# A change to a kernel

A Trainium2 kernel in Tile. Each change is traced through the code before it is run; then its result is given, and at the end why.

## The inputs

From the reference program:

~~~python
D_MODEL = 1024
BATCH = 1
SEQ = 256
DEPTH = 1
HEAD_DIM = 64
RWKV_HEADS = D_MODEL // HEAD_DIM
RWKV_WIDTH = RWKV_HEADS * HEAD_DIM
DECAY_LORA = 64
AAA_LORA = 64
GATE_LORA = 160
RWKV_COLS = 3 * RWKV_WIDTH + DECAY_LORA + AAA_LORA + GATE_LORA
GN_EPS = 64e-5
ATTN_PAIRS = ((128, 1), (512, 4), (2048, 16))
ATTN_GROUPS = 3
ATTN_HEADS_PER_GROUP = 4
ATTN_HEADS = ATTN_GROUPS * ATTN_HEADS_PER_GROUP
ATTN_WIDTH = ATTN_HEADS * HEAD_DIM
N_BRANCHES = 2
IN_COLS = RWKV_COLS + 3 * ATTN_WIDTH + N_BRANCHES * D_MODEL
D_FF = 2816
RMS_EPS = 1e-6
NEG_INF = -1e30
DEPTH_2 = 2
CTX_LEN = 256
GRID_W = 64
NORM_EPS = 1e-6
ML_HEADS = 4
ML_DK = 256
ML_DV = 256
ML_W = ML_HEADS * ML_DV
ML_CHUNK = 128
DA_HEADS = 8
DA_DH = 64
DA_DV = 2 * DA_DH
DA_QK_W = DA_HEADS * 2 * DA_DH
DA_V_W = DA_HEADS * DA_DV
Q_BLOCK = 128
ROPE_BASE = 10000.0
FN_GROUPS = 4
FN_GC = 256
FN_W = FN_GROUPS * FN_GC
N_BRANCH = 3
D_FF_2 = -(-8 * D_MODEL // (3 * 256)) * 256
D_IN = sum(IN_SPLITS)
def setup_inputs(seed=0):
    out = dict(first_inputs(seed))
    for name, value in second_inputs(seed + 1).items():
        if name != "x":
            out[name + "_2"] = value
    return out
def setup_inputs(seed=0):
    import zlib
    import numpy as np
    out = dict(_drawn_inputs(seed))
    spreads = {}
    factors = {'b_gate': 4.469,
     'rwkv_w2': 8.0,
     'rwkv_a0': 5.036,
     'rwkv_k_k': 2.939,
     'rwkv_ln_b': 8.0,
     'attn_q_norm': 8.0,
     'attn_k_norm': 8.0,
     'norm_g_2': 5.396,
     'ml_head_g_2': 8.0,
     'da_lam_2': 3.852,
     'da_head_g_2': 8.0,
     'final_g_2': 2.789}
    for name, (base, spread) in spreads.items():
        noise = np.random.default_rng([zlib.crc32(name.encode()), seed]).standard_normal(out[name].shape)
        drawn = base * np.exp(spread * noise) if base else spread * noise
        out[name] = __import__('jax').numpy.asarray(drawn.astype(out[name].dtype))
    for name, factor in factors.items():
        out[name] = (out[name] * factor).astype(out[name].dtype)
    return out
~~~

## The kernel

This version passes the check below. Parts that the changes do not touch are left out, as marked.

~~~python
import math
from contextlib import ExitStack
import numpy as np
import concourse.bass as bass
import concourse.tile as tile
from concourse import mybir
from concourse._compat import with_exitstack
F32 = mybir.dt.float32
F32R = mybir.dt.float32r
I32 = mybir.dt.int32
AF = mybir.ActivationFunctionType
ALU = mybir.AluOpType
AX = mybir.AxisListType
PSUM = bass.MemoryType.PSUM
DRAM = bass.MemoryType.DRAM
PLAN = "0000k000aa0000kk0010g010a0111gaa11aaa1aaa111a1aa11aa11a1aa"
P = 128
NQ, NH, NG, NWR, NWS, NS = 21, 16, 4, 4, 3, 2
D = 1024
KD = D // P
D_FF = 2816
FF_PARTS = ((0, 8), (8, 8), (16, 6))
RWKV_COLS = 3360
ATTN_COL = RWKV_COLS
GATE_COL = RWKV_COLS + 3 * 768
U_Q, U_K, U_V, U_O, U_G = 0, 1024, 2048, 3072, 4096
U_DQ, U_DK, U_DV, U_FN, U_GATE = 4112, 5136, 6160, 7184, 8208
ZDEC = -0.5 * math.exp(-0.5)
NEG = -1e30
CONST_COLS = {}
# ... lines 31 to 34 left out
    def put(name, a):
        a = np.asarray(a, f)
        CONST_COLS[name] = (sum(p.shape[1] for p in parts), a.shape[1])
        parts.append(a)
    same = (i[:, None] // 64) == (i[None, :] // 64)
# ... lines 40 to 88 left out
    def __init__(self, b, nk, w=256):
        self.b, self.nk, self.w, self.m, self.parts = b, nk, w, 1024 // w, {}
    def part(self, s, g):
        if (s, g) not in self.parts:
            n = min(self.m, self.nk - self.m * g)
            self.parts[s, g] = (self.b.q([P, n, self.w], F32R, "xh"), self.b.q([P, n, self.w], F32R, "xl"))
        return self.parts[s, g]
    def toks(self, kc, t0, n):
        self.b.need(self, t0, n)
        o = t0 % self.w
        return tuple(x[:, kc % self.m, o:o + n] for x in self.parts[t0 // self.w, kc // self.m])
    def dst(self, kc, n, t):
        o = t * P % self.w
        a = kc % self.m
        return tuple(x[:, a:a + n, o:o + P] for x in self.part(t * P // self.w, kc // self.m))
    def dst_span(self, kc, n, t0, nt):
        a, o = kc % self.m, t0 % self.w
        return tuple(x[:, a:a + n, o:o + nt] for x in self.part(t0 // self.w, kc // self.m))
class Builder:
    def __init__(self, ctx, tc, a):
        self.tc, self.nc, self.a = tc, tc.nc, a
        e = ctx.enter_context
        self.cp = e(tc.tile_pool(name="const", bufs=1))
        self.wp = e(tc.tile_pool(name="weights", bufs=1))
        self.dp = e(tc.tile_pool(name="scratch", bufs=1, space=DRAM))
        self.ph = e(tc.tile_pool(name="work", bufs=1, reuse_waits="tile"))
        self.ps = e(tc.tile_pool(name="psum", bufs=1, space=PSUM, reuse_waits="tile"))
        self.kb = None
        self.side, self.fine, self.rate, self.turn = iter(()), iter(()), 1.5, 0.0
        self.pending, self.credit, self.sums = [], 0, {}
    def identity(self):
        self.ident = self.cp.tile([P, P], F32, name="ident")
        self.nc.sync.dma_start(out=self.ident, in_=self.a["k_base"][:, 0:P])
    def constants(self):
        kb = self.a["k_base"]
        self.kb = self.cp.tile([P, kb.shape[1] - P], F32, name="kbase")
        self.nc.sync.dma_start(out=self.kb, in_=kb[:, P:])
    def c(self, name):
        o, n = CONST_COLS[name]
        return self.kb[:, o - P:o - P + n]
    def inner(self):
        return self.tc.tile_pool(name="inner", bufs=1, reuse_waits="tile")
    def q(self, shape, dt=F32, name="q"):
        return self.ph.tile(shape, dt, tag="q", bufs=NQ, name=name)
    def h(self, shape, dt=F32, name="h"):
        return self.ph.tile(shape, dt, tag="h", bufs=NH, name=name)
    def s(self, n, name, tag=None, bufs=None, dt=F32):
        return self.ph.tile([P, n], dt, tag=tag or name, name=name, bufs=bufs or NS)
    def g(self):
        return self.ps.tile([P, 512], F32, tag="g", bufs=NG, name="g")
    def t(self, name="t"):
        return self.ps.tile([P, 512], F32, tag="t", bufs=8 - NG, name=name)
    def load_row(self, dst, row):
        self.nc.sync.dma_start(out=dst, in_=row.partition_broadcast(P))
    def weights(self, nk, segs, per=2):
# ... lines 144 to 146 left out
        for k0 in range(0, nk, per):
# ... lines 148 to 152 left out
            raw = self.wp.tile([P, per, cols], F32, tag="wr", bufs=NWR, name="wr")
# ... lines 154 to 159 left out
            wh = self.wp.tile([P, per, cols], F32R, tag="wh", bufs=NWS, name="wh")
            wl = self.wp.tile([P, per, cols], F32R, tag="wl", bufs=NWS, name="wl")
# ... lines 162 to 165 left out
    def products(self, acc, xT, nk, part, toks):
        nc = self.nc
        for t, n0, n1 in toks:
            if t not in acc:
                acc[t] = self.g()
            for kc, wh, wl in part:
                xh, xl = xT.toks(kc, t * P, P)
                o_ = acc[t][:, n0:n1]
                nc.tensor.matmul(o_, xh, wh[:, n0:n1], start=(kc == 0), stop=False)
                nc.tensor.matmul(o_, xh, wl[:, n0:n1], start=False, stop=False)
                nc.tensor.matmul(o_, xl, wh[:, n0:n1], start=False, stop=(kc == nk - 1))
    def gemm(self, xT, nk, segs, toks):
        self.aside()
        acc = {}
        for part in self.weights(nk, segs):
            self.products(acc, xT, nk, part, toks)
            self.tick(len(toks))
        return acc
    def gemm_t(self, xT, nk, segs, w):
# ... lines 185 to 187 left out
        per = 512 // w
# ... lines 189 to 195 left out
        for f, t0, ps in turns:
            o = f % per * w + t0
            o_ = acc[f // per][:, o:o + n]
            fs = slice(f * P, (f + 1) * P)
            for kc, wh, wl in (x for part in ps for x in part):
                xh, xl = xT.toks(kc, t0, n)
                nc.tensor.matmul(o_, wh[:, fs], xh, start=(kc == 0), stop=False)
                nc.tensor.matmul(o_, wh[:, fs], xl, start=False, stop=False)
                nc.tensor.matmul(o_, wl[:, fs], xh, start=False, stop=(kc == nk - 1))
        return acc
    def aside(self):
        for _ in range(2):
            next(self.side, None)
    def gemm_groups(self, xT, nk, segs, groups):
        parts = list(self.weights(nk, segs))
        for toks in groups:
            acc = {}
            for part in parts:
                self.products(acc, xT, nk, part, toks)
                self.tick(len(toks))
            yield acc
        self.aside()
    @staticmethod
    def pipeline(items, stages):
        n = len(stages)
        for i in range(len(items) + n - 1):
            for j, stage in enumerate(stages):
                if 0 <= i - j < len(items):
                    stage(items[i - j])
            yield
    def rsqrt(self, m, n, name):
        nc = self.nc
        y = self.s(n, name + "_y")
        w = self.s(n, name + "_w")
        nc.vector.tensor_scalar(out=y.bitcast(I32), in0=m.bitcast(I32), scalar1=-0.5, scalar2=float(0x5F3759DF),
                                op0=ALU.mult, op1=ALU.add)
        for _ in range(3):
            nc.vector.tensor_tensor(out=w, in0=y, in1=y, op=ALU.mult)
            nc.vector.scalar_tensor_tensor(out=w, in0=w, scalar=-0.5, in1=m, op0=ALU.mult, op1=ALU.mult)
            nc.vector.scalar_tensor_tensor(out=y, in0=w, scalar=1.5, in1=y, op0=ALU.add, op1=ALU.mult)
        return y
    def put_split(self, dst, src, scale=None):
        hi, lo = dst
        if scale is None:
            self.nc.scalar.copy(out=hi, in_=src)
            self.nc.vector.tensor_tensor(out=lo, in0=src, in1=hi.bitcast(F32), op=ALU.subtract)
        else:
            self.nc.scalar.activation(out=hi, in_=src, func=AF.Copy, scale=scale)
            self.nc.vector.scalar_tensor_tensor(out=lo, in0=src, scalar=scale, in1=hi.bitcast(F32),
                                                op0=ALU.mult, op1=ALU.subtract)
    def to_split(self, src, n, xT, kc, t):
        for c in range(0, n, 4):
            g = min(4, n - c)
            p = self.t("tr")
            for j in range(g):
                self.nc.tensor.transpose(p[:, j * P:(j + 1) * P], src[:, (c + j) * P:(c + j + 1) * P], self.ident)
            d = 0
            while d < g:
                k = kc + c + d
                m = min(g - d, xT.m - k % xT.m)
                self.put_split(xT.dst(k, m, t), p[:, d * P:(d + m) * P].rearrange("p (k t) -> p k t", t=P))
                d += m
    def first_half(self, t, x):
        nc = self.nc
        a = self.sums[t] = self.s(1, "rn_a", bufs=4)
        nc.scalar.activation(out=self.h([P, 512], F32, "junk"), in_=x[:, 0:512], func=AF.Square, accum_out=a)
        nc.vector.tensor_scalar(out=a, in0=a, scalar1=-0.5 / D, scalar2=-0.5e-6, op0=ALU.mult, op1=ALU.add)
# ... lines 263 to 273 left out
        for _ in range(3):
# ... lines 275 to 277 left out
    def norm_steps(self, xT, t, x, gain, shift):
        nc = self.nc
        hn = self.q([P, D], F32, "hn")
        half = lambda v, c: v[:, c:c + 512]
        if shift is not None:
            nc.vector.tensor_tensor(out=half(hn, 0), in0=half(x, 0), in1=half(gain, 0), op=ALU.mult)
# ... lines 284 to 297 left out
    def later(self, xT, t, *args):
        steps = self.norm_steps(xT, t, *args)
        next(steps)
        self.pending += [(xT, t, steps)] * 2
        self.credit = -3
    def tick(self, n):
        self.credit += n
        while self.pending and self.credit > 0:
            next(self.pending.pop(0)[2])
            self.credit -= 2
    def need(self, xT, t0, n):
        while any(x is xT and t0 <= t * P < t0 + n for x, t, _ in self.pending):
            next(self.pending.pop(0)[2])
    def ffn(self, X, xT, groups, w_in, w_out, scale, gates, nxt):
        nc = self.nc
        toks = [t for g in groups for t in g]
        whole = lambda g, n: [(t, 0, n) for t in g]
        res = self.updates(X, scale, gates)
        w = xT.w
        per = 512 // w
        for k0, kn in FF_PARTS:
            aT = SplitT(self, kn, w)
            c = 0
            while c < kn * P:
# ... lines 322 to 324 left out
                if c0 == 0:
# ... lines 326 to 329 left out
                    U = self.gemm(xT, KD, [up], whole(toks, n))
# ... lines 331 to 335 left out
                if n * per == 512:
                    sg = [self.silu_part(g) for g in self.gemm_t(xT, KD, [gate], w)]
                    U = self.gemm_t(xT, KD, [up], w)
                else:
                    G = self.gemm_t(xT, KD, [gate, up], w)
                    U = G[len(G) // 2:]
# ... lines 342 to 346 left out
            W = [[(w_out, k0 * P, c * 512, 512)] for c in range(2)]
# ... lines 348 to 352 left out
    def updates(self, X, scale, gates):
        def res(g, c, Y):
            sl = slice(c * 512, (c + 1) * 512)
            for t in g:
                self.residual(X[t][:, sl], Y[t], scale, None if gates is None else gates[t // 2][:, sl])
        return res
    def normed(self, X, rows, w=256):
        xT = SplitT(self, KD, w)
        def done(g):
            for t in g:
                self.later(xT, t, X[t], *rows[t // 2])
        return xT, done
    def outgoing(self, X, xT, nk, W, groups, res, done):
        whole = lambda g: [(t, 0, 512) for t in g]
        def begin(g):
            for t in g:
                self.first_half(t, X[t])
# ... lines 370 to 383 left out
    def silu_part(self, p):
        n = p.shape[1]
        th = self.h([P, n], F32, "th")
        self.nc.scalar.activation(out=th, in_=p, func=AF.Tanh, scale=0.5)
        self.nc.vector.scalar_tensor_tensor(out=th, in0=th, scalar=1.0, in1=p, op0=ALU.add, op1=ALU.mult)
        return th
    def residual(self, x, y, scale, gate):
        nc = self.nc
        if gate is None:
            nc.vector.scalar_tensor_tensor(out=x, in0=y, scalar=scale, in1=x, op0=ALU.mult, op1=ALU.add)
        else:
            w = self.h([P, 512], F32, "rs")
            nc.vector.scalar_tensor_tensor(out=w, in0=y, scalar=scale, in1=gate, op0=ALU.mult, op1=ALU.mult)
            nc.vector.tensor_tensor(out=x, in0=x, in1=w, op=ALU.add)
    def shift(self, acc, n, mu, pr, pv):
        nc = self.nc
        for t in range(2):
            nc.scalar.copy(out=pr[:, t, :], in_=acc[t][:, :n])
        nc.gpsimd.memset(pv[0:1, 0, :], 0.0)
        nc.sync.dma_start(out=pv[1:113, :, :], in_=pr[0:112, :, :])
        nc.sync.dma_start(out=pv[113:P, :, :], in_=pr[112:P - 1, :, :])
        nc.sync.dma_start(out=pv[0:1, 1, :], in_=pr[P - 1:P, 0, :])
        nc.vector.tensor_tensor(out=pv, in0=pv, in1=pr, op=ALU.subtract)
        nc.vector.tensor_tensor(out=pv, in0=pv, in1=mu[:, None, :].to_broadcast([P, 2, n]), op=ALU.mult)
        nc.vector.tensor_tensor(out=pr, in0=pr, in1=pv, op=ALU.add)
    def mu_row(self, c0, n):
        m = self.h([P, n], F32, "mu")
        self.load_row(m, self.a["rwkv_mu"][0, c0:c0 + n])
        return m
# ... lines 413 to 438 left out
    def rwkv_keys(self, xT, hh, st):
        for c0, name in ((1024, "k"), (0, "r"), (2048, "v")):
            acc = self.gemm(xT, KD, [(self.a["w_in"][0], 0, c0 + hh * 512, 512)], [(0, 0, 512), (1, 0, 512)])
            st[name] = self.q([P, 2, 512], F32, "pr")
            pv = self.q([P, 2, 512], F32, "pv")
            self.shift(acc, 512, self.mu_row(c0 + hh * 512, 512), st[name], pv)
            yield
    def rwkv_prep(self, hh, st):
        nc, a = self.nc, self.a
        hs = slice(hh * 512, (hh + 1) * 512)
        bc2 = lambda r: r[:, None, :].to_broadcast([P, 2, 512])
        v16 = lambda x: x.rearrange("p t (h k) -> p (t h) k", k=64)
        def row(name, ap):
            r = self.h([P, 512], F32, name)
            self.load_row(r, ap)
            return r
# ... lines 455 to 499 left out
        XA = [self.q([P, 2, 512], F32, "XA") for _ in range(2)]
# ... lines 501 to 520 left out
        GB = self.ip.tile([P, 2, 2, 4, 2, 192], F32, tag="GB", bufs=1, name="GB")
        WV = [self.q([P, 2, 8, 64], F32, "WV") for _ in range(2)]
        for t in range(2):
            for c in range(2):
                own, opp = slice(64 * c, 64 * c + 64), slice(64 * (1 - c), 64 * (1 - c) + 64)
                nc.sync.dma_start(out=WV[t][opp, c, :, :], in_=v[own, t, :].rearrange("p (h k) -> p h k", k=64))
                for par in range(2):
                    sl = slice(64, 128) if par == 0 else slice(128, 192)
                    pick = lambda x: x[own, t, :].rearrange("p (a b k) -> p a b k", b=2, k=64)[:, :, par, :]
                    nc.sync.dma_start(out=GB[own, t, par, :, c, sl], in_=pick(bt))
                    nc.sync.dma_start(out=GB[opp, t, par, :, c, sl], in_=pick(kt))
        AR, BK = [], []
        for t in range(2):
# ... lines 534 to 547 left out
            BK.append(bk)
        st.update(v=v, XA=XA, WV=WV, GB=GB, AR=AR, BK=BK, eC=eC, bon=bon)
        yield
    def rwkv_half(self, hh, st, yT):
        yield from self.rwkv_prep(hh, st)
        yield from self.rwkv_solve(hh, st, yT)
    def rwkv_solve(self, hh, st, yT):
        nc, a = self.nc, self.a
        hs = slice(hh * 512, (hh + 1) * 512)
        bc2 = lambda r: r[:, None, :].to_broadcast([P, 2, 512])
        v16 = lambda x: x.rearrange("p t (h k) -> p (t h) k", k=64)
        def row(name, ap):
            r = self.h([P, 512], F32, name)
            self.load_row(r, ap)
            return r
        v, XA, WV, GB, AR, BK, eC, bon = (st[x] for x in ("v", "XA", "WV", "GB", "AR", "BK", "eC", "bon"))
        gm = self.c("gmask")
        for t in range(2):
            for par in range(2):
                rows = slice(64 * par, 64 * par + 64)
                for pp in range(2):
                    p = self.t("gr")
                    for e in range(4):
                        pair, c = 2 * pp + e // 2, e % 2
                        nc.tensor.matmul(p[:, e * P:(e + 1) * P], BK[t][rows, pair, c].rearrange("p s k -> p (s k)"),
                                         AR[t][rows, pair, c].rearrange("p s k -> p (s k)"), start=True, stop=True)
                    pv_ = p.rearrange("p (a c s k) -> p a c s k", a=2, c=2, s=2)
                    r_sl = slice(128, 192) if par == 0 else slice(64, 128)
                    mb = lambda o: gm[:, None, None, o:o + 64].to_broadcast([P, 2, 2, 64])
                    nc.vector.tensor_tensor(out=GB[:, t, par, 2 * pp:2 * pp + 2, :, 0:64], in0=pv_[:, :, :, 0, :],
                                            in1=mb(0), op=ALU.mult)
                    nc.vector.tensor_tensor(out=GB[:, t, par, 2 * pp:2 * pp + 2, :, r_sl], in0=pv_[:, :, :, 1, :],
                                            in1=mb(64), op=ALU.mult)
        GBf = GB.rearrange("p t a b c k -> p (t a b) c k")
        yield
        FS = self.q([P, 32, 32], F32, "FS")
        T = self.h([P, 32, 16], F32, "T")
        for c in range(2):
            for i in range(2):
                o = 64 * c + 32 * i
                src = GBf[o:o + 32, :, c, 32 * i:32 * i + 32].rearrange("p e t -> p t e")
                nc.vector.transpose(out=FS[o:o + 32].rearrange("p t (e z) -> p t e z", z=2),
                                    in_=src[:, :, :, None].to_broadcast([32, 32, 16, 2]))
        nc.sync.dma_start(out=T.rearrange("p t m -> p (t m)"), in_=a["k_fsi"])
        for s_ in range(31):
# ... lines 593 to 595 left out
            pr_ = self.ip.tile([P, 256], F32, tag="fsp", name="fsp", bufs=2)
# ... lines 597 to 601 left out
        TB = self.h([P, 16, 32], F32, "TB")
        TT = self.q([P, 16, 64], F32, "TT")
# ... lines 604 to 612 left out
        for c in range(2):
            b0, b1 = slice(64 * c, 64 * c + 32), slice(64 * c + 32, 64 * c + 64)
            for e in range(16):
                nc.tensor.matmul(pq[b1, e * 32:(e + 1) * 32], GBf[b0, e, c, 32:64], TB[b0, e, :], start=True, stop=True)
            nc.scalar.copy(out=qs[b1].rearrange("p e j -> p (e j)"), in_=pq[b1, :])
        for c in range(2):
# ... lines 619 to 629 left out
        O = self.q([P, 2, 8, 64], F32, "O")
        def norm(t):
# ... lines 632 to 644 left out
            nc.vector.tensor_tensor(out=O2, in0=O2, in1=v[:, t, :], op=ALU.add)
            ts = slice(t * P, (t + 1) * P)
            pg = self.t("pg")
            nc.tensor.matmul(pg, self.lg[:, 0, ts], g2, start=True, stop=False)
            nc.tensor.matmul(pg, self.lg[0:32, 1, ts], g2b, start=False, stop=True)
            nc.vector.tensor_tensor(out=O2, in0=O2, in1=pg, op=ALU.mult)
        def turn(t):
            self.to_split(O[:, t].rearrange("p h k -> p (h k)"), 4, yT, hh * 4, t)
        S = None
        idn = self.ident
        for t in range(2):
            par_i = lambda h: (h % 2, h // 2)
            eidx = lambda h: t * 8 + (h % 2) * 4 + h // 2
            p1 = self.t("p1")
            for h in range(8):
                for c in range(2):
                    own, opp = slice(64 * c, 64 * c + 64), slice(64 * (1 - c), 64 * (1 - c) + 64)
                    nc.tensor.matmul(p1[own, h * 64:(h + 1) * 64], GBf[opp, eidx(h), c, 0:64], WV[t][opp, c, h, :],
                                     start=True, stop=True)
            nc.vector.tensor_copy(out=XA[t][:, 1, :], in_=p1)
            Ta = self.h([P, 8, 64], F32, "Ta")
            for hq in range(2):
                p2 = self.t("p2")
                for h4 in range(4):
                    h = hq * 4 + h4
                    for c in range(2):
                        own = slice(64 * c, 64 * c + 64)
                        nc.tensor.matmul(p2[own, h4 * P:(h4 + 1) * P], TT[own, eidx(h), :],
                                         XA[t][own, :, h * 64:(h + 1) * 64], start=True, stop=True)
                p2v = p2.rearrange("p (h s k) -> p h s k", h=4, s=2)
                nc.scalar.copy(out=Ta[:, hq * 4:hq * 4 + 4, :], in_=p2v[:, :, 0, :])
                for c in range(2):
                    own = slice(64 * c, 64 * c + 64)
                    (nc.scalar.copy if c else nc.vector.tensor_copy)(out=WV[t][own, c, hq * 4:hq * 4 + 4, :], in_=p2v[own, :, 1, :])
            yield
            RG = self.q([P, 4, 2, 2, 64], F32, "RG")
            for c in range(2):
                p3 = self.t("p3")
                own = slice(64 * c, 64 * c + 64)
                for pair in range(4):
                    for par in range(2):
                        h = pair * 2 + par
                        nc.tensor.matmul(p3[64 * par:64 * par + 64, pair * P:(pair + 1) * P], Ta[own, h, :],
                                         GBf[own, eidx(h), c, 64:192], start=True, stop=True)
                p3v = p3.rearrange("p (a s k) -> p a s k", a=4, s=2)
                for par in range(2):
                    rows = slice(64 * par, 64 * par + 64)
                    gs, rs_ = (0, 1) if par == 0 else (1, 0)
                    nc.vector.tensor_tensor(
                        out=RG[rows, :, c, gs, :], in0=p3v[rows, :, gs, :],
                        in1=idn[rows, None, 64 * par:64 * par + 64].to_broadcast([64, 4, 64]), op=ALU.add)
                    nc.vector.tensor_tensor(
                        out=RG[rows, :, c, rs_, :], in0=p3v[rows, :, rs_, :], in1=AR[t][rows, :, c, 1, :], op=ALU.add)
            yield
            if t:
                norm(0)
            for c in range(2):
                ch = 2 * t + c
                Ov = O.rearrange("p t (a b) k -> p t b a k", b=2)
                own = slice(64 * c, 64 * c + 64)
                pf = []
                for par in range(2):
                    rows, orow = slice(64 * par, 64 * par + 64), slice(64 * (1 - par), 64 * (1 - par) + 64)
                    p = self.t("pf")
                    for pair in range(4):
                        h = pair * 2 + par
                        o_ = p[:, pair * 64:(pair + 1) * 64]
                        nc.tensor.matmul(o_, GBf[:, eidx(h), c, 64:192], WV[t][:, c, h, :], start=True, stop=(ch == 0))
                        if ch:
                            nc.tensor.matmul(o_, RG[rows, pair, c].rearrange("p s k -> p (s k)"), S[rows, pair, :],
                                             start=False, stop=True)
                    pfv = p[:, 0:256].rearrange("p (a k) -> p a k", a=4)
                    pf.append(pfv)
                    nc.scalar.copy(out=Ov[own, t, par], in_=pfv[orow])
                if ch < 3:
                    S = self.ip.tile([P, 4, 64], F32, tag="S", bufs=2, name="S")
                    eCv = eC.rearrange("p (a x) -> p a x", x=4)
                    for par in range(2):
                        rows = slice(64 * par, 64 * par + 64)
                        nc.vector.tensor_tensor(out=S[rows], in0=pf[par][rows],
                                                in1=eCv[rows, :, ch:ch + 1].to_broadcast([64, 4, 64]), op=ALU.mult)
                yield
            if t:
                turn(0)
        norm(1)
        yield
        turn(1)
    def dilated(self, xT):
        nc, a = self.nc, self.a
        W = a["w_in"][0]
        gq, gk = self.s(1, "gq", bufs=1), self.s(1, "gk", bufs=1)
        for par in range(2):
            nc.sync.dma_start(out=gq[64 * par:64 * par + 64, :], in_=a["attn_q_norm"].rearrange("o d -> d o"))
            nc.sync.dma_start(out=gk[64 * par:64 * par + 64, :], in_=a["attn_k_norm"].rearrange("o d -> d o"))
        nc.vector.tensor_scalar(out=gq, in0=gq, scalar1=0.125, scalar2=None, op0=ALU.mult)
        V = [self.q([P, 768], F32, "dv") for _ in range(2)]
        for c0, n in ((0, 512), (512, 256)):
            acc = self.gemm(xT, KD, [(W, 0, ATTN_COL + 1536 + c0, n)], [(0, 0, n), (1, 0, n)])
            for t in range(2):
                nc.scalar.copy(out=V[t][:, c0:c0 + n], in_=acc[t][:, :n])
        yield
        Y = [self.q([P, 768], F32, "dy") for _ in range(2)]
        nm = self.s(24, "dnm", bufs=1)
        den = self.s(24, "dden", bufs=1)
        qk, masks = {}, {}
        def prep(g):
            acc = self.gemm(xT, KD, [(W, 0, ATTN_COL + g * 256, 256), (W, 0, ATTN_COL + 768 + g * 256, 256)],
                            [(0, 0, 512), (1, 0, 512)])
            dm = masks[g] = self.h([P, 384], F32, "dm")
            nc.sync.dma_start(out=dm, in_=a["k_dil"][:, g * 384:(g + 1) * 384])
            qkT = qk[g] = self.q([P, 4, 256], F32, "qkT")
            sqs = []
            for t in range(2):
                sq = self.h([P, 512], F32, "dsq")
                sqs.append(sq)
                nc.scalar.activation(out=sq, in_=acc[t], func=AF.Square)
                ms = self.s(8, "dms")
                nc.vector.tensor_reduce(out=ms, in_=sq.rearrange("p (h k) -> p h k", k=64), axis=AX.X, op=ALU.add)
                nc.vector.tensor_scalar(out=ms, in0=ms, scalar1=1.0 / 64, scalar2=1e-6, op0=ALU.mult, op1=ALU.add)
                rs = self.rsqrt(ms, 8, "drs")
                nc.vector.tensor_tensor(out=sq.rearrange("p (h k) -> p h k", k=64),
                                        in0=acc[t].rearrange("p (h k) -> p h k", k=64),
                                        in1=rs[:, :, None].to_broadcast([P, 8, 64]), op=ALU.mult)
            yield
            for t, sq in enumerate(sqs):
                p = self.t("tr")
                for j in range(4):
                    nc.tensor.transpose(p[:, j * P:(j + 1) * P], sq[:, j * P:(j + 1) * P], self.ident)
                pv = p.rearrange("p (j t) -> p j t", t=P)
                ts = slice(t * P, (t + 1) * P)
                nc.scalar.activation(out=qkT[:, 0:2, ts], in_=pv[:, 0:2, :], func=AF.Copy, scale=gq[:, 0:1])
                nc.scalar.activation(out=qkT[:, 2:4, ts], in_=pv[:, 2:4, :], func=AF.Copy, scale=gk[:, 0:1])
        def scores(it):
            g, h = it["at"]
            qkT = qk[g]
            rows = slice(64 * (h % 2), 64 * (h % 2) + 64)
            qh, kh = qkT[rows, h // 2, :], qkT[rows, 2 + h // 2, :]
            ps = self.t("sc")
            nc.tensor.matmul(ps[:, 0:P], qh[:, 0:P], kh[:, 0:P], start=True, stop=True)
# ... lines 784 to 791 left out
        def turn(it):
            p = self.t("tr")
            for j in range(3):
                nc.tensor.transpose(p[:, j * P:(j + 1) * P], it["sc"][:, j * P:(j + 1) * P], self.ident)
            it["pT"] = pT = self.h([P, 3 * P], F32, "dpT")
            nc.scalar.copy(out=pT, in_=p[:, :3 * P])
        def values(it):
            (g, h), pT = it["at"], it["pT"]
            po = self.t("po")
            vs = slice((g * 4 + h) * 64, (g * 4 + h) * 64 + 64)
            nc.tensor.matmul(po[:, 0:64], pT[:, 0:P], V[0][:, vs], start=True, stop=True)
            nc.tensor.matmul(po[:, 64:128], pT[:, P:2 * P], V[0][:, vs], start=True, stop=False)
            nc.tensor.matmul(po[:, 64:128], pT[:, 2 * P:3 * P], V[1][:, vs], start=False, stop=True)
            for t in range(2):
                nc.scalar.copy(out=Y[t][:, vs], in_=po[:, 64 * t:64 * t + 64])
        yield from prep(0)
        yield
        for g in range(3):
            if g < 2:
                yield from prep(g + 1)
                yield
            for _ in self.pipeline([{"at": (g, h)} for h in range(4)], (scores, turn, values)):
                yield
        v3 = lambda x: x.rearrange("p (a g) -> p a g", g=3)
        nM = self.s(8, "dnM", bufs=1)
        nc.vector.tensor_reduce(out=nM, in_=v3(nm), axis=AX.X, op=ALU.min)
# ... lines 818 to 832 left out
    def gate_chunk(self, xT, W, col, w, bias=None):
        out = []
        for i, acc in enumerate(self.gemm_t(xT, KD, [(W, 0, col, 256)], w)):
            th = self.h([P, 512], F32, "gate")
            if bias is None:
                self.nc.scalar.activation(out=th, in_=acc, func=AF.Tanh, scale=0.5)
            else:
                for f in range(2):
                    s = slice(256 * f, 256 * f + 256)
                    self.nc.scalar.activation(out=th[:, s], in_=acc[:, s], func=AF.Tanh, scale=0.5, bias=bias[:, f:f + 1])
            out.append(th)
        return out
    def merged(self, w):
        M = [self.q([P, 2, 512], F32, "merged") for _ in range(w // 128)]
        return [m[:, i, :] for m in M for i in range(2)]
    def project(self, yT, nk, W, c0, n, w, gates, M, first):
        nc = self.nc
        i0 = c0 * w // P // 512
        acc = self.gemm_t(yT, nk, [(W, 0, c0, n)], w)
        for i, (p, g) in enumerate(zip(acc, gates)):
            m = M[i0 + i]
            if first:
                nc.vector.scalar_tensor_tensor(out=m, in0=g, scalar=1.0, in1=p, op0=ALU.add, op1=ALU.mult)
            else:
                nc.vector.scalar_tensor_tensor(out=g, in0=g, scalar=1.0, in1=p, op0=ALU.add, op1=ALU.mult)
                nc.vector.tensor_tensor(out=m, in0=m, in1=g, op=ALU.add)
        return range(i0, i0 + len(acc))
    def last_projection(self, X, yT, nk, W, w, gates, M, first, w_out, groups, res, nxt):
        mT = SplitT(self, KD, w)
        per = 512 // w
        n = 512 // per
        for c0 in range(0, D, n):
            for i in self.project(yT, nk, W, c0, n, w, gates(c0), M, first):
                self.put_split(mT.dst_span(i * per, per, 0, w), M[i].rearrange("p (k t) -> p k t", t=w))
        self.outgoing(X, mT, KD, [[(w_out, 0, c * 512, 512)] for c in range(2)], groups, res, nxt())
    def first_block(self, X, nxt):
# ... lines 869 to 871 left out
        def normed(which):
            gain = self.q([P, D], F32, "gain")
            self.load_row(gain, a[which + "_norm"][0])
            xT, done = self.normed(X, {0: (gain, None)})
            keep.append(xT)
            return done
# ... lines 878 to 882 left out
        def side():
            self.constants()
            self.condition()
            yield
            self.fine, self.rate = self.ada(0, 0, 2 * D), 0.6
        self.side = side()
        with self.inner() as self.ip:
            self.ffn(X, keep.pop(), groups, a["ffn1_w_in"][0], a["ffn1_w_out"][0], 0.25, None, lambda: normed("mix"))
            for it in (self.side, self.fine):
                for _ in it:
                    pass
        xT = keep.pop()
        with self.inner() as self.ip:
            yT = SplitT(self, KD)
            M = []
            kept = self.dp.tile([8, P, 512], F32, name="gates")
# ... lines 899 to 901 left out
            def gate_work():
                for i in (4, 5, 6, 7, 0, 1, 2, 3):
                    g, = self.gate_chunk(xT, a["w_in"][0], GATE_COL + i * 256, 256, bias[:, 2 * i:2 * i + 2])
                    nc.sync.dma_start(out=kept[i], in_=g)
                    if i % 2:
                        yield
            def gate(i):
                g = self.h([P, 512], F32, "gk")
                nc.sync.dma_start(out=g, in_=kept[i])
                return [g]
            def fill():
                yield from self.dilated(xT)
                for _ in gw:
                    yield
                M.extend(self.merged(256))
                for c in range(4):
                    self.project(self.yB, 6, a["w_proj_attn"][0], c * 256, 256, 256, gate(4 + c), M, True)
                    if c % 2:
                        yield
            S = [{}, {}]
# ... lines 922 to 930 left out
            for x in "0k1ga":
                for _ in fills[x]:
                    pass
        self.last_projection(X, yT, KD, a["w_proj_rwkv"][0], 256, lambda c0: gate(c0 // 256), M, False, a["w_out"][0], groups,
                             self.updates(X, 0.5, None), lambda: normed("ffn2"))
        self.side = self.context()
        with self.inner() as self.ip:
# ... lines 938 to 942 left out
    def condition(self):
        nc, a = self.nc, self.a
        cv = self.cp.tile([P, KD, 2], F32, name="cond")
        nc.sync.dma_start(out=cv[:, :, 0], in_=a["c_2"][0].rearrange("(k p) -> p k", p=P))
        nc.sync.dma_start(out=cv[:, :, 1], in_=a["c_ctx_2"].rearrange("(k p) -> p k", p=P))
        w = self.s(16, "condt", bufs=1)
        wv = w.rearrange("p (k s) -> p k s", s=2)
        nc.scalar.activation(out=wv, in_=cv, func=AF.Tanh, scale=0.5)
        nc.vector.tensor_scalar(out=wv, in0=wv, scalar1=0.5, scalar2=0.5, op0=ALU.mult, op1=ALU.add)
        nc.vector.tensor_tensor(out=cv, in0=cv, in1=wv, op=ALU.mult)
        self.cond = cv
    def ada(self, l, c0=0, c1=6 * D):
        nc, a = self.nc, self.a
        if l not in self.mod:
            self.mod[l] = self.dp.tile([2, 6 * D], F32, name=f"ada{l}")
        rows = self.mod[l]
        pool = self.ip
        new = lambda name, bufs: pool.tile([P, 512], F32, tag=name, bufs=bufs, name=name)
        one = self.s(1, "one", bufs=1)
        nc.gpsimd.memset(one, 1.0)
        def load(c, k):
            raw = new("wa", 4)
            nc.sync.dma_start(out=raw, in_=a["w_ada_2"][l, k * P:(k + 1) * P, c:c + 512])
            if k:
                return raw, None
            b = new("ab", 2)
            nc.gpsimd.memset(b, 0.0)
            nc.sync.dma_start(out=b[0:1, :], in_=a["b_ada_2"][l:l + 1, c:c + 512])
            return raw, [b, b]
        def finish(c, acc):
            p = self.t("ada")
            out = new("ao", 2)
            at = [slice(32 * s, 32 * s + 1) for s in range(2)]
            for o, x in zip(at, acc):
                nc.tensor.matmul(p[o, :], one, x, start=True, stop=True)
            for s, o in enumerate(at):
                nc.scalar.copy(out=out[o, :], in_=p[o, :])
                nc.sync.dma_start(out=rows[s:s + 1, c:c + 512], in_=out[o, :])
        steps = [(c, k) for c in range(c0, c1, 512) for k in range(KD)]
        loads = [load(*x) for x in steps[:3]]
        last = None
        for i, (c, k) in enumerate(steps):
# ... lines 985 to 988 left out
            for s in range(2):
# ... lines 990 to 992 left out
                acc[s] = y
            if k == 1 and last:
                finish(*last)
            if k == KD - 1:
# ... lines 997 to 999 left out
    def mod_row(self, l, s, i):
        r = self.q([P, D], F32, "mod")
        self.nc.sync.dma_start(out=r, in_=self.mod[l][s, i * D:(i + 1) * D].partition_broadcast(P))
        return r
    def mods(self, l, i, streams):
        nc = self.nc
        g = self.q([P, D], F32, "ng")
        self.load_row(g, self.a["norm_g_2"][l, 0 if i == 0 else 1])
        out = {}
        for s in streams:
            sc = self.mod_row(l, s, i + 1)
            nc.vector.scalar_tensor_tensor(out=sc, in0=sc, scalar=1.0, in1=g, op0=ALU.add, op1=ALU.mult)
            out[s] = (sc, self.mod_row(l, s, i))
        return out
    ORDER = ((2, 3, 0, 1), (3, 2, 1, 0))
    def ml_gates(self, xT, W, l):
        nc, a = self.nc, self.a
        w = self.ph.tile([P, KD, 16], F32, tag="mlgw", bufs=1, name="mlgw")
        wh = self.ph.tile([P, KD, 16], F32R, tag="mlgh", bufs=1, name="mlgh")
        wl = self.ph.tile([P, KD, 16], F32R, tag="mlgl", bufs=1, name="mlgl")
# ... lines 1020 to 1024 left out
        for s in (1, 0):
            o_ = p[0:16, 256 * (1 - s):256 * (2 - s)]
            for k in range(KD):
                xh, xl = xT.toks(k, 256 * s, 256)
                nc.tensor.matmul(o_, wh[:, k, :], xh, start=(k == 0), stop=False)
                nc.tensor.matmul(o_, wh[:, k, :], xl, start=False, stop=False)
                nc.tensor.matmul(o_, wl[:, k, :], xh, start=False, stop=(k == KD - 1))
        g = self.h([16, 512], F32, "mlg16")
        nc.scalar.activation(out=g, in_=p[0:16, :], func=AF.Identity, bias=gb, scale=1.0)
        turned = lambda x: x.rearrange("p (s t) -> p s t", s=2)[:, :, ::-1]
        rows = []
        for kind in range(2):
            p = self.t("mlr")
# ... lines 1038 to 1040 left out
            nc.vector.tensor_copy(out=r[32:64, :].rearrange("p (s t) -> p s t", s=2), in_=turned(p[32:64, :]))
            rows.append(r)
        I, Fg = rows
        w = self.h([64, 512], F32, "mlw")
        nc.vector.scalar_tensor_tensor(out=w, in0=Fg, scalar=-1.0, in1=Fg, op0=ALU.mult, op1=ALU.max)
# ... lines 1046 to 1048 left out
        z = self.ph.tile([64, P], F32, tag="mlz", bufs=1, name="mlz")
        nc.gpsimd.memset(z, 0.0)
        b = self.h([64, 512], F32, "mlb")
        M = self.h([64, 512], F32, "mlM")
        mp = self.ph.tile([64, 8], F32, tag="mlmp", bufs=1, name="mlmp")
# ... lines 1054 to 1093 left out
    def mlcol(self, x, d, h, t):
        o = (self.ORDER[d].index(t) * 5 + x) * 8 + d * 4 + h
        return self.mlcols[d][:, o:o + 1]
    def mlstm(self, xT, W, l, outs, yT):
# ... lines 1098 to 1100 left out
        m1 = lambda n, name: self.ip.tile([P, n], F32, tag="m1", bufs=self.nm1, name=name)
        for h in range(4):
            cols = [(t, 0, 512) if t in outs else (t, 256, 512) for t in range(4)]
            K, QKT, V, aT = {}, {}, {}, {}
            def product(segs):
                if h == 0:
                    for acc in self.gemm_groups(xT, KD, segs, [[c for c in cols if c[0] // 2 == s] for s in ((1, 0), (0, 1))[l]]):
                        yield from ((t, n0, n1, acc[t]) for t, n0, n1 in cols if t in acc)
                else:
                    acc = self.gemm(xT, KD, segs, cols)
                    yield from ((t, n0, n1, acc[t]) for t, n0, n1 in cols)
# ... lines 1112 to 1123 left out
            for t, n0, n1, acc in product([(W, 0, U_O + h * 256, 256), (W, 0, U_V + h * 256, 256)]):
                V[t] = self.ip.tile([P, 514], F32, tag="vo", bufs=self.nvo, name="vo")
# ... lines 1126 to 1129 left out
            for t in outs:
# ... lines 1131 to 1133 left out
                S = self.ip.tile([P, P], F32, tag="S", bufs=2, name="S")
# ... lines 1135 to 1148 left out
            H, C = {}, [None, None]
            for j in range(4):
                for d in range(2):
# ... lines 1152 to 1177 left out
                    if j < 3:
                        kw = m1(256, "kw")
                        nc.scalar.activation(out=kw, in_=K[t], func=AF.Copy, scale=self.mlcol(4, d, h, t))
                        Cn = self.ip.tile([P, 2, 258], F32, tag="C", bufs=4, name="C")
# ... lines 1182 to 1220 left out
    def diffattn(self, xT, W, l, outs, yT):
# ... lines 1222 to 1234 left out
        for g in range(2):
            kh, kl = (self.ip.tile([P, 4, 512], F32R, tag=n, bufs=1, name=n) for n in ("kh", "kl"))
# ... lines 1237 to 1257 left out
            for t in range(4):
                V[t] = self.ip.tile([P, 512], F32, tag="hx", bufs=8, name="dav")
                nc.scalar.copy(out=V[t], in_=acc[t])
            Y = {t: self.ip.tile([P, 512], F32, tag="hx", bufs=8, name="day") for t in outs}
            def scores(it):
                h, t = it["at"]
                it["k0"] = k0 = 0 if t < 2 else 256
                n = 512 - k0
                it["st"] = st = self.s(6, "dast")
                it["e"] = []
                for m in range(2):
                    rows = slice(64 * m, 64 * m + 64)
                    ps = self.t("sc")
                    qh, ql = (x[rows, h, :] for x in qT[t])
                    nc.tensor.matmul(ps[:, 0:n], qh, kh[rows, h, k0:512], start=True, stop=False)
                    nc.tensor.matmul(ps[:, 0:n], qh, kl[rows, h, k0:512], start=False, stop=False)
                    nc.tensor.matmul(ps[:, 0:n], ql, kh[rows, h, k0:512], start=False, stop=True)
                    nc.vector.tensor_reduce(out=st[:, m:m + 1], in_=ps[:, 0:n], axis=AX.X, op=ALU.max, negate=True)
                    em = self.h([P, n], F32, "dae")
# ... lines 1277 to 1279 left out
            def weights(it):
                e, st, n = it["e"], it["st"], 512 - it["k0"]
                nc.vector.reciprocal(out=st[:, 4:6], in_=st[:, 2:4])
                nc.vector.tensor_tensor(out=st[:, 5:6], in0=st[:, 5:6], in1=lam[:, 0:1], op=ALU.mult)
                nc.vector.tensor_scalar(out=e[1], in0=e[1], scalar1=st[:, 5:6], scalar2=None, op0=ALU.mult)
                nc.vector.scalar_tensor_tensor(out=e[0], in0=e[0], scalar=st[:, 4:5], in1=e[1], op0=ALU.mult,
                                               op1=ALU.subtract)
                p = self.t("tr")
                for j in range(n // P):
                    nc.tensor.transpose(p[:, j * P:(j + 1) * P], e[0][:, j * P:(j + 1) * P], self.ident)
                it["aT"] = aT = self.h([P, n], F32, "daaT")
                nc.scalar.copy(out=aT, in_=p[:, 0:n])
            def values(it):
                (h, t), aT, k0 = it["at"], it["aT"], it["k0"]
                n = 512 - k0
                po = self.t("po")
                for j in range(n // P):
                    nc.tensor.matmul(po[:, 0:P], aT[:, j * P:(j + 1) * P], V[k0 // P + j][:, h * P:(h + 1) * P],
                                     start=(j == 0), stop=(j == n // P - 1))
                nc.scalar.copy(out=Y[t][:, h * P:(h + 1) * P], in_=po[:, 0:P])
            for _ in self.pipeline([{"at": (h, t)} for h in range(4) for t in outs], (scores, weights, values)):
                pass
            for t in outs:
# ... lines 1303 to 1312 left out
    def fourier(self, xT, W, outs, yT):
# ... lines 1314 to 1317 left out
        nc.sync.dma_start(out=dc.rearrange("p a b -> p (a b)"), in_=self.a["k_dft"][:, 512:1536])
        pair = lambda x: x.rearrange("p (c k) -> p c k", c=2)
        for c in range(2):
            acc = self.gemm(xT, KD, [(W, 0, U_FN + c * 512, 512)], [(t, 0, 512) for t in outs])
            Z = {}
# ... lines 1323 to 1325 left out
            for s in sorted({t // 2 for t in outs}):
                for g in range(2):
# ... lines 1328 to 1336 left out
                    for co in range(2):
                        for w, (a, b) in enumerate(((0, 129), (129, 256))):
                            for cc in range(2):
                                nc.tensor.matmul(p[:, co * 256 + a:co * 256 + b],
                                                 dc[:, cc, w * 256 + co * P:w * 256 + co * P + P],
                                                 x[:, cc * 256 + a:cc * 256 + b], start=(cc == 0), stop=(cc == 1))
                    y, pv = self.h([P, 512], F32, "fy"), pair(p)
                    yv = pair(y)
                    nc.scalar.copy(out=y, in_=p)
                    nc.vector.tensor_tensor(out=yv[:, :, 255:128:-1], in0=yv[:, :, 1:128], in1=pv[:, :, 129:256],
# ... lines 1347 to 1349 left out
    def second_layer(self, l, X, xT, nxt):
# ... lines 1351 to 1355 left out
        W = a["w_in_2"][l]
        w = P * len(outs)
        n = w
        M = self.merged(w)
        keep = []
        def ffn_norm():
            x, done = self.normed(X, self.mods(l, 3, streams), 256 * len(streams))
            keep.append(x)
            return done
        for b, (fn, wb) in enumerate((("mlstm", "w_br_ml_2"), ("diffattn", "w_br_da_2"), ("fourier", "w_br_fn_2"))):
            yT = SplitT(self, KD, w)
            gate = lambda c0: [g for c in range(c0, c0 + n, 256) for g in self.gate_chunk(xT, W, U_GATE + b * D + c, w)]
            if fn == "fourier":
                with self.inner() as self.ip:
# ... lines 1370 to 1386 left out
            res = self.updates(X, 0.5, {s: self.mod_row(l, s, 2) for s in streams})
            self.last_projection(X, yT, KD, a[wb][l], w, gates.get, M, False, a["w_out_2"][l], groups, res, ffn_norm)
        gates = {s: self.mod_row(l, s, 5) for s in streams}
        if l == 0:
# ... lines 1391 to 1395 left out
    def context_tiles(self, X):
        for t in (2, 3):
            X[t] = self.q([P, D], F32, "xc")
            self.nc.sync.dma_start(out=X[t], in_=self.a["ctx_2"][0, (t - 2) * P:(t - 1) * P, :])
    def context(self):
        X = {}
        xT, done = self.normed(X, self.mods(0, 0, (1,)))
        self.xT = xT
        self.context_tiles(X)
        for t in (2, 3):
            done((t,))
            yield
    def run(self, out):
        nc, a = self.nc, self.a
        X = {t: self.cp.tile([P, D], F32, name=f"X{t}") for t in range(2)}
        nc.sync.dma_start(out=X[0], in_=a["x"][0, 0:P, :])
        self.mod = {}
        def first():
            rows = self.mods(0, 0, (0,))
            return lambda g: [self.later(self.xT, t, X[t], *rows[0]) for t in g]
        def second():
            for _ in self.fine:
                pass
            self.xT, done = self.normed(X, self.mods(1, 0, (1, 0)))
            return done
        def last():
            g = self.q([P, D], F32, "fg")
            self.load_row(g, a["final_g_2"])
            def done(group):
                for t in group:
                    y = self.q([P, D], F32, "y")
                    r = self.rms(t, X[t], y[:, 512:D])
                    for c in range(0, D, 512):
                        nc.vector.scalar_tensor_tensor(out=y[:, c:c + 512], in0=X[t][:, c:c + 512], scalar=r[:, 0:1],
                                                       in1=g[:, c:c + 512], op0=ALU.mult, op1=ALU.mult)
                        nc.sync.dma_start(out=out[0, t * P:(t + 1) * P, c:c + 512], in_=y[:, c:c + 512])
            return done
# ... lines 1433 to 1435 left out
_INS = ['x', 'ffn1_norm', 'ffn1_w_in', 'ffn1_w_out', 'mix_norm', 'w_in', 'b_gate', 'rwkv_mu', 'rwkv_w0', 'rwkv_w2',
# ... lines 1437 to 1441 left out
def two_block_kernel(ctx, tc, ins, out):
    Builder(ctx, tc, ins).run(out)
_OUTS = [((1, 256, 1024), 'float32')]
def kernel(**inputs):
# ... lines 1446 to 1449 left out
    from concourse.bass_utils import run_bass_kernel_spmd as _run
    nc = _bacc.Bacc("TRN2", target_bir_lowering=False, num_devices=1)
    arrays, ins = {}, {}
    host = {name: _np.ascontiguousarray(inputs[name]) for name in _INS}
    host.update(shape_constants())
    for name, a in host.items():
        arrays[f"in_{name}_dram"] = a
        ins[name] = nc.dram_tensor(f"in_{name}_dram", a.shape, _mybir.dt.from_np(a.dtype), kind="ExternalInput").ap()
    shape, dtype = _OUTS[0]
    out = nc.dram_tensor("out_0_dram", shape, _mybir.dt.from_np(_np.dtype(dtype)), kind="ExternalOutput").ap()
# ... lines 1460 to 1464 left out
~~~

## The check

Each version is built for the chip and then run in the instruction-level simulator with its race detector on. The run must end, and the outputs must be finite and agree with the reference within bounds. A version can fail by a data race, a semaphore race, a deadlock, NaN or inf, wrong values, a read of memory that it has not written, or a refusal by the build. The simulator fills memory that was never written with NaN and refuses most reads of bytes that still belong to an earlier tile. Tile gives a tile its slot at its first write; tiles of one tag take their slots in the order in which the code first writes them, while other ready work may be reordered; a deadlock over slots is found when the kernel is built.

## Change 1, to the kernel above

~~~diff
--- before.py
+++ after.py
@@ -702,18 +702,23 @@
                 ch = 2 * t + c
                 Ov = O.rearrange("p t (a b) k -> p t b a k", b=2)
                 own = slice(64 * c, 64 * c + 64)
+                banks = [self.t("pf") for _ in range(2)]
+                at = lambda par, pair: banks[par][:, pair * 64:(pair + 1) * 64]
+                for par in range(2):
+                    for pair in range(4):
+                        h = pair * 2 + par
+                        nc.tensor.matmul(at(par, pair), GBf[:, eidx(h), c, 64:192], WV[t][:, c, h, :], start=(pair == 0),
+                                         stop=(ch == 0 and pair == 3))
+                if ch:
+                    for pair in range(4):
+                        for par in range(2):
+                            rows = slice(64 * par, 64 * par + 64)
+                            nc.tensor.matmul(at(par, pair), RG[rows, pair, c].rearrange("p s k -> p (s k)"),
+                                             S[rows, pair, :], start=False, stop=(pair == 3))
                 pf = []
                 for par in range(2):
-                    rows, orow = slice(64 * par, 64 * par + 64), slice(64 * (1 - par), 64 * (1 - par) + 64)
-                    p = self.t("pf")
-                    for pair in range(4):
-                        h = pair * 2 + par
-                        o_ = p[:, pair * 64:(pair + 1) * 64]
-                        nc.tensor.matmul(o_, GBf[:, eidx(h), c, 64:192], WV[t][:, c, h, :], start=True, stop=(ch == 0))
-                        if ch:
-                            nc.tensor.matmul(o_, RG[rows, pair, c].rearrange("p s k -> p (s k)"), S[rows, pair, :],
-                                             start=False, stop=True)
-                    pfv = p[:, 0:256].rearrange("p (a k) -> p a k", a=4)
+                    orow = slice(64 * (1 - par), 64 * (1 - par) + 64)
+                    pfv = banks[par][:, 0:256].rearrange("p (a k) -> p a k", a=4)
                     pf.append(pfv)
                     nc.scalar.copy(out=Ov[own, t, par], in_=pfv[orow])
                 if ch < 3:
~~~

### Trace

1. The diff has one hunk, in the chunk loop of `rwkv_solve`.
- `banks = [self.t("pf") for _ in range(2)]`: both PSUM tiles (tag "t", bufs 8 − NG = 4, [128, 512] fp32, one bank each) are named before the matmuls.
- First new loop: all `GBf × WV` matmuls, par outer and pair inner, with `start=(pair == 0)` and `stop=(ch == 0 and pair == 3)`. Each output is `banks[par][:, pair*64:(pair+1)*64]`.
- Second new loop, for `ch > 0`: the `RG × S` matmuls, pair outer and par inner, with `start=False` and `stop=(pair == 3)`.
- The old per-pair start/stop groups are removed. The copies into `Ov` now follow all matmuls and read `banks[par][:, 0:256]`.

2. Shapes and operands. `GBf[:, eidx(h), c, 64:192]` is [128, 128] stationary and `WV[t][:, c, h, :]` is [128, 64] moving, so the output is [128, 64] on all four quadrants. `RG[rows, pair, c]` flattened is [64, 128] and `S[rows, pair, :]` is [64, 64], both starting at partition 64·par, and the output is again [128, 64]. The inputs are SBUF tiles and the output is fp32 PSUM. Columns reach 4·64 = 256 of 512, inside one bank. The indices `h = pair*2 + par` and `eidx(h)` equal those of the removed loop.

3. Do the written-bits give the right sums? The Trainium skill, "PSUM — Partial Sum Buffer", states that a first matmul clears the bits of the whole bank on the quadrants it writes, and that a matmul without the flag overwrites where the bit is clear and adds where it is set. Trip t=0, c=0 (ch=0), bank par=0:
- pair 0, start=True: bits cleared for 512 columns × 4 quadrants, columns 0:64 written and set.
- pair 1, start=False: columns 64:128 are clear, so it overwrites and sets them.
- pairs 2 and 3: columns 128:192 and 192:256 overwritten the same way, with stop on pair 3.

Bank par=1 is a second live tile, so it is a different bank, and its pair-0 start leaves bank 0 untouched. Stale data left by the slot's earlier tile is overwritten and never added.

4. Trip t=0, c=1 (ch=1). After the first loop each bank has columns 0:256 set on all quadrants. The second loop issues (pair 0, par 0), (0, 1), (1, 0), … (3, 1), all with start=False. No start falls on either bank between the two loops, since each bank's only start is its pair-0 matmul. Each RG matmul therefore adds onto its own block and gives GB·WV + RG·S, the two terms the removed code summed, in the same order. Trips ch=2 and ch=3 repeat this with t=1. Had `start=True` stayed on every pair, pair 3 would have cleared the bits of pairs 0 to 2, and `start=(pair == 0)` is the line that avoids this. This is the first of the two idioms that page lists: one start per bank × quadrant, with disjoint columns.

5. Stop flags. For ch=0 each bank has one start (pair 0) and one stop (pair 3 of the first loop), and the second loop is skipped. For ch>0 the first loop has no stop, and the second puts one stop on (3, 0) for bank 0 and one on (3, 1) for bank 1. Each bank thus sees one start, then accumulating writes, then one stop as its last matmul. The readers (`nc.scalar.copy(out=Ov[own, t, par], in_=pfv[orow])` and the `S` multiply) are written after that stop.

6. Is there a row-tile collision in a bank? The same page warns that two TensorE writes from different row tiles of one tiling mode into one bank × quadrant collide. The RG matmuls with par=0 use rows 0:64 and those with par=1 use rows 64:128, and they now alternate and may overlap on the array. `at(par, pair)` sends rows 0:64 only to `banks[0]` and rows 64:128 only to `banks[1]`, so each row tile has its own bank. Two neighbours on TensorE remain:
- The last full-row matmul (par 1, pair 3, bank 1) is followed by (0, 0) on rows 0:64 into bank 0, a different bank.
- Next comes (0, 1) on rows 64:128 into bank 1. It shares array rows with the earlier 128-row matmuls into that bank, so the two are not disjoint row tiles of one tiling mode. The Trainium skill, "TensorE: Matmul & The Clock Gate", states that matmuls start and end in program order, so the add follows the overwrite.

7. Who writes the read bytes first? `S` is None at ch=0 and `if ch:` guards its use. At ch=1 the second loop reads the `S` written at the end of ch=0 by the two `tensor_tensor` calls over rows 0:64 and 64:128, with all 4 pairs covered. The new `S` is created only after the matmuls are traced (`if ch < 3`), and with bufs=2 it takes the other slot. At ch=3, `S` from ch=2 is read and none is written. `RG` is written for both c and both par in the block before. `rows` was dropped from the copy loop, but the `S` loop sets its own `rows`, and `orow` is still defined. The PSUM columns read are 0:256 on all 128 partitions, all written in step 3.

8. Can the slots of tag "t" deadlock? First writes go bank 0 then bank 1, the order of creation. Before the change both tiles were already live together when ch < 3, because `pf[0]` and `pf[1]` are both read by the `S` multiply after both groups. The new order is this: for ch > 0, bank 0's copy waits for matmul (3, 0), which is now written after bank 1's first write, so both banks are likely live together, also at ch=3. That needs 2 of 4 slots. No `yield` lies between `banks = …` and the last reader, so other generators cannot be traced in between. The printed users of tag "t" that are traced earlier (such as `p1`, `p2` and `p3`) evacuate their tile within the same block and do not depend on these banks. The rest of `scores`, `norm` and the fill schedule are left out and are not judged. On the printed lines earlier tiles release independently, so two slots come free.

9. Cross-engine order. The removed block held no explicit waits, since Tile derives them from tile accesses. ScalarE and VectorE reads of a bank follow all its matmuls as read-after-write, and same-bank pairs of two engines are serialized by Tile. Previously the copy of bank 0 could overlap matmuls into bank 1. Now it can overlap only matmul (3, 1), which is again in the other bank. Space is unchanged: PSUM stays at 4 + 4 banks and no SBUF tile is added.

10. Weighing. No fault is certain on any schedule. The riskiest new access is the start-less first write to columns 64:256 of each bank followed by a later add. It is closed by `start=(pair == 0)`, which clears the whole bank on all four quadrants once, with no second start on that bank. The next risk is the alternating row tiles, closed by `banks[par]`. What remains possible is an objection to a group whose start, middle and stop matmuls address different columns, or slot pressure from code left out, and the printed lines show neither. The version is expected to pass.

Verdict before the run: it passes the check (chance of passing: 88 in 100).

### Result

The version passed the check. It also gave the right result on a Trainium2 chip.

## Why change 1 passed

A near version failed with a data race:

~~~text
PsumBankConflict: PSUM bank conflict (core 0): PE WRITE(pf_3592) and the earlier PE WRITE(pf_3592) both use PSUM bank 4, partitions 0-31, and nothing orders them: the earlier instruction is PE instruction #1972 and engine PE is only synchronized with PE instructions through #1960. PSUM collision: two Tensor Engine matmuls from different row tiles (stationary operands at SBUF partitions 0 and 64, tiling mode 64x128) write the same PSUM bank quadrant (partitions 0-127 and 0-127) without ordering. The PE array runs different row tiles of one tiling mode concurrently; on trn2 this is NRT error 1004 (PSUM_COLLISION) at 4 or more fp32 columns per matmul and silently wrong sums at 1-2 columns.
[cut]
~~~

From that version to this one:

~~~diff
--- before.py
+++ after.py
@@ -703,11 +703,11 @@
                 Ov = O.rearrange("p t (a b) k -> p t b a k", b=2)
                 own = slice(64 * c, 64 * c + 64)
-                p = self.t("pf")
-                at = lambda par, pair: p[:, (par * 4 + pair) * 64:(par * 4 + pair + 1) * 64]
+                banks = [self.t("pf") for _ in range(2)]
+                at = lambda par, pair: banks[par][:, pair * 64:(pair + 1) * 64]
                 for par in range(2):
                     for pair in range(4):
                         h = pair * 2 + par
-                        nc.tensor.matmul(at(par, pair), GBf[:, eidx(h), c, 64:192], WV[t][:, c, h, :], start=(h == 0),
-                                         stop=(ch == 0 and h == 7))
+                        nc.tensor.matmul(at(par, pair), GBf[:, eidx(h), c, 64:192], WV[t][:, c, h, :], start=(pair == 0),
+                                         stop=(ch == 0 and pair == 3))
                 if ch:
                     for pair in range(4):
@@ -715,9 +715,9 @@
                             rows = slice(64 * par, 64 * par + 64)
                             nc.tensor.matmul(at(par, pair), RG[rows, pair, c].rearrange("p s k -> p (s k)"),
-                                             S[rows, pair, :], start=False, stop=(pair == 3 and par == 1))
+                                             S[rows, pair, :], start=False, stop=(pair == 3))
                 pf = []
                 for par in range(2):
                     orow = slice(64 * (1 - par), 64 * (1 - par) + 64)
-                    pfv = p[:, par * 256:par * 256 + 256].rearrange("p (a k) -> p a k", a=4)
+                    pfv = banks[par][:, 0:256].rearrange("p (a k) -> p a k", a=4)
                     pf.append(pfv)
                     nc.scalar.copy(out=Ov[own, t, par], in_=pfv[orow])
~~~

The weakest place is the new `RG × S` loop. It alternates `par` innermost, so neighbouring matmuls take their stationary operand `RG[rows, pair, c]` from partitions 0:64 and 64:128, and each writes all 128 PSUM partitions. The deciding rule comes from the Trainium skill, "PSUM — Partial Sum Buffer": writes from different row tiles of one tiling mode must not reach one bank quadrant together. The message states the same rule.

The near version used one tile, `p = self.t("pf")`, with blocks at `(par * 4 + pair) * 64`: 8 × 64 = 512 columns, all in one bank. The message reports two PE writes to `pf_3592` in bank 4, with stationary operands at partitions 0 and 64 in tiling mode 64x128. These are two `RG` matmuls of opposite `par`, the only 64-row writers of that tile. Disjoint columns did not separate them. That version on a chip: not run.

Here `banks = [self.t("pf") for _ in range(2)]` and `at = lambda par, pair: banks[par][...]` give each row tile its own bank, as the per-`par` `p = self.t("pf")` did in the original kernel. With two banks each needs its own clearing, and `start=(pair == 0)` gives exactly one per bank, so pairs 1 to 3 overwrite and the `RG` terms add.

The trace in hindsight. The forecast was right, and step 6 decided it: `banks[par]` keeps rows 0:64 and 64:128 in separate banks, the hazard that the near version's message reports. Step 10 ranked this second, behind the written-bits of steps 3 and 4.

Step 9 is false in "it can overlap only matmul (3, 1)". At ch=0 the second loop is skipped, so bank 0's copy can overlap all four `GBf × WV` matmuls into bank 1, still a different bank.

Step 8 rested partly on left-out lines (`scores`, `norm`, the fill schedule). The pass settles both doubts of step 10: the check accepted groups spanning different columns, and the build found no slot deadlock.

To carry over. When a change interleaves or packs matmuls whose stationary operands start at partitions 0 and 64, check that row tiles of one tiling mode which write the same partitions without ordering each have their own PSUM bank, since disjoint columns of one bank do not separate them. Then, where several groups are open in one bank × quadrant at once, count the `start=True` flags: one per bank × quadrant, issued before every accumulating write to it.
